# A change to a kernel

A Trainium2 kernel in Tile. Each change is traced through the code before it is run; then its result is given, and at the end why.

## The inputs

From the reference program:

~~~python
D_MODEL = 1024
BATCH = 1
SEQ = 512
DEPTH = 2
MEM_LEN = 256
HEAD_DIM = 64
N_CONV_GROUPS = 6
CONV_CH = N_CONV_GROUPS * HEAD_DIM
CONV_WIDTH = 31
N_Q_HEADS = 6
N_KV_HEADS = 2
SWA_Q = N_Q_HEADS * HEAD_DIM
SWA_KV = N_KV_HEADS * HEAD_DIM
WINDOW = 128
BLOCK = 128
N_MEM_HEADS = 4
MEM_W = N_MEM_HEADS * HEAD_DIM
D_MIX = CONV_CH + SWA_Q + MEM_W
D_IN = 2 * CONV_CH + SWA_Q + 2 * SWA_KV + MEM_W
D_FF = 2816
ROPE_THETA = 10000.0
EPS = 1e-6
kernel_name = "hymba_style_conformer_swa_memory_macaron"
_drawn_inputs = setup_inputs
def setup_inputs(seed: int = 0) -> dict:
    key = jax.random.key(seed)
    ks = iter(jax.random.split(key, 32))
    f32 = jnp.float32
    def w(shape, fan_in):
        return jax.random.normal(next(ks), shape, f32) * (fan_in ** -0.5)
    def gain(shape):
        return 1.0 + 0.02 * jax.random.normal(next(ks), shape, f32)
    def bias(shape):
        return 0.02 * jax.random.normal(next(ks), shape, f32)
    L = DEPTH
    x = jax.random.normal(next(ks), (BATCH, SEQ, D_MODEL), f32)
    mem = jax.random.normal(next(ks), (BATCH, MEM_LEN, D_MODEL), f32)
    positions = jnp.broadcast_to(jnp.arange(SEQ, dtype=jnp.int32)[None, :], (BATCH, SEQ))
    return {
        "x": x,
        "mem": mem,
        "positions": positions,
        "ffn1_norm": gain((L, D_MODEL)),
        "ffn1_w1": w((L, D_MODEL, D_FF), D_MODEL),
        "ffn1_w3": w((L, D_MODEL, D_FF), D_MODEL),
        "ffn1_w2": w((L, D_FF, D_MODEL), D_FF),
        "mix_norm": gain((L, D_MODEL)),
        "w_in": w((L, D_MODEL, D_IN), D_MODEL),
        "conv_w": w((L, CONV_WIDTH, CONV_CH), CONV_WIDTH),
        "conv_b": bias((L, CONV_CH)),
        "conv_ln_g": gain((L, CONV_CH)),
        "conv_ln_b": bias((L, CONV_CH)),
        "swa_q_norm": gain((L, HEAD_DIM)),
        "swa_k_norm": gain((L, HEAD_DIM)),
        "swa_sinks": jax.random.normal(next(ks), (L, N_Q_HEADS), f32),
        "mem_norm": gain((L, D_MODEL)),
        "w_mem_kv": w((L, D_MODEL, 2 * MEM_W), D_MODEL),
        "mem_q_norm": gain((L, HEAD_DIM)),
        "mem_k_norm": gain((L, HEAD_DIM)),
        "w_out": w((L, D_MIX, D_MODEL), D_MIX),
        "ffn2_norm": gain((L, D_MODEL)),
        "ffn2_w1": w((L, D_MODEL, D_FF), D_MODEL),
        "ffn2_w3": w((L, D_MODEL, D_FF), D_MODEL),
        "ffn2_w2": w((L, D_FF, D_MODEL), D_FF),
        "final_norm": gain((L, D_MODEL)),
    }
def setup_inputs(seed=0):
    import zlib
    import numpy as np
    out = dict(_drawn_inputs(seed))
    spreads = {}
    factors = {'ffn1_norm': 4.298,
     'mix_norm': 4.484,
     'conv_ln_g': 4.572,
     'conv_ln_b': 5.1,
     'swa_q_norm': 8.0,
     'swa_k_norm': 8.0,
     'swa_sinks': 27.8,
     'mem_norm': 8.0,
     'mem_q_norm': 8.0,
     'mem_k_norm': 8.0,
     'ffn2_norm': 5.182,
     'conv_b': 2.765}
    for name, (base, spread) in spreads.items():
        noise = np.random.default_rng([zlib.crc32(name.encode()), seed]).standard_normal(out[name].shape)
        drawn = base * np.exp(spread * noise) if base else spread * noise
        out[name] = __import__('jax').numpy.asarray(drawn.astype(out[name].dtype))
    for name, factor in factors.items():
        out[name] = (out[name] * factor).astype(out[name].dtype)
    return out
~~~

## The kernel

This version passes the check below. Parts that the changes do not touch are left out, as marked.

~~~python
import math
from contextlib import ExitStack, nullcontext
import numpy as np
import concourse.bass as bass
import concourse.tile as tile
from concourse import mybir
from concourse._compat import with_exitstack
F32 = mybir.dt.float32
F32R = mybir.dt.float32r
I32 = mybir.dt.int32
AF = mybir.ActivationFunctionType
ALU = mybir.AluOpType
AX = mybir.AxisListType
ALL = slice(None)
P = 128
D = 1024
S = 512
L = 2
MEM = 256
KD = D // P
NT = S // P
FF = 2816
NF = FF // P
QUARTERS = ((0, 6), (6, 6), (12, 6), (18, 4))
CC = 3
TAPS = 31
PAD = TAPS - 1
CCH = 384
NH = 6
NM = 4
HD = 64
EPS = 1e-6
NEG = -1e30
HEADS = (0, 3, 1, 4, 2, 5)
N_FFN1, N_MIX, N_FFN2, N_FIN, N_MEM = range(5)
UNIT = 1024
NC_SMALL = CC * TAPS + 3 * CC
ROW = 4 * HD + NH
PI2 = 2.0 * math.pi
MAGIC = 12582912.0
EARLY = 48
ORDER = "c00 c01 q0 c10 q1 c11 Q0 q2 q3 Q1 c20 c21 Q2 v0 Q3 v1 V0 V1 g0 v2 V2 g1 v3 V3 a t0 t1 t2 s"
def cut(v, bits):
    m, e = math.frexp(v)
    return math.ldexp(math.floor(m * 2**bits), e - bits)
def parts(v):
    a = cut(v, 12)
    b = cut(v - a, 12)
    return a, b, float(np.float32(v - a - b))
@with_exitstack
def trunk(ctx: ExitStack, tc: tile.TileContext, xT, memT, pos, w1a, w3a, w2a, w1b, w3b, w2b,
          wconv, wqk, wvm, wmem, wout, gains, small, rows, consts, out):
    nc = tc.nc
    V, G, A, T = nc.vector, nc.gpsimd, nc.scalar, nc.tensor
    const = ctx.enter_context(tc.tile_pool(name="const", bufs=1))
    res = ctx.enter_context(tc.tile_pool(name="res", bufs=1))
    wst = ctx.enter_context(tc.tile_pool(name="wst", bufs=4))
    gp = ctx.enter_context(tc.tile_pool(name="gp", bufs=4))
    tmp = ctx.enter_context(tc.tile_pool(name="tmp", bufs=4))
    sml = ctx.enter_context(tc.tile_pool(name="sml", bufs=4))
    ps_mm = ctx.enter_context(tc.tile_pool(name="ps_mm", bufs=3, space=bass.MemoryType.PSUM))
    ps_ax = ctx.enter_context(tc.tile_pool(name="ps_ax", bufs=2, space=bass.MemoryType.PSUM))
    turn, tail = [0], [None]
    def queued():
        return tc.issue_after(tail[0].ins)
    def mm():
        turn[0] += 1
        return bank([P, S], "mm" if turn[0] % 4 else "cf")
    def bank(shape, tag):
        if tag == "mm":
            return ps_mm.tile(shape, F32, tag=tag, name=tag)
        return ps_ax.tile(shape, F32, tag=tag, name=tag, bufs=1 if tag == "cf" else 2)
    def tm(name, tag="t", bufs=None):
        return tmp.tile([P, S], F32, tag=tag, name=name, **({"bufs": bufs} if bufs else {}))
    def sm(n, name, tag="s", bufs=9):
        return sml.tile([P, 8], F32, tag=tag, name=name, bufs=bufs)[:, 0:n]
    def raw_tile(src, cols):
        raw = wst.tile([P, UNIT], F32, tag="raw", name="raw", bufs=3)
        nc.sync.dma_start(raw[:, 0:cols], src)
        return raw
    h = res.tile([P, KD, S], F32, name="h")
    gn = const.tile([P, L, 5, KD], F32, name="gn")
    nc.sync.dma_start(gn, gains)
    first = []
    for w in (w1a, w3a):
        first.append(wst.tile([P, UNIT], F32, tag="raw", name="raw", bufs=3))
# ... lines 87 to 94 left out
    cst = const.tile([P, P + 256 + 32], F32, name="cst")
# ... lines 96 to 99 left out
    par = const.tile([P, L, NC_SMALL], F32, name="par")
    nc.sync.dma_start(par, small)
    rw = const.tile([P, L, ROW], F32, name="rw")
    nc.sync.dma_start(rw, rows)
    posi = const.tile([P, NT], I32, name="posi")
    nc.sync.dma_start(posi, pos)
    onesq = const.tile([P, P], F32, name="onesq")
    V.memset(onesq, 1.0)
    nhalf = const.tile([P, 8], F32, name="nhalf")
    V.memset(nhalf, -0.5)
    ypad = const.tile([P, CC, PAD + S], F32, name="ypad")
# ... lines 111 to 113 left out
    nsink = const.tile([P, L, NH], F32, name="nsink")
    V.tensor_scalar(out=nsink, in0=rw[:, :, 4 * HD : 4 * HD + NH], scalar1=-1.0, scalar2=None, op0=ALU.mult)
    def split(hi, lo, x, on):
        A.activation(hi, x, AF.Copy)
        on.tensor_tensor(out=lo, in0=x, in1=hi.bitcast(F32), op=ALU.subtract)
    def split_by_dma(hi, lo, x, src):
        A.activation(hi, x, AF.Copy)
        A.activation(lo, x, AF.Copy, scale=-1.0)
        G.dma_start(lo, src, accum_op=ALU.add)
    def split_scaled(hi, lo, x, col):
        A.activation(hi, x, AF.Copy, scale=col)
        V.scalar_tensor_tensor(out=lo, in0=x, scalar=col, in1=hi.bitcast(F32), op0=ALU.mult, op1=ALU.subtract)
    def pair():
        return (wst.tile([P, UNIT], F32R, tag="whi", name="whi"), wst.tile([P, UNIT], F32R, tag="wlo", name="wlo"))
    def weights(src, cols, on, own=None):
        hi, lo = own or pair()
        if first:
            raw = first.pop(0)
            for c in halves:
                split(hi[:, c], lo[:, c], raw[:, c], V)
            return hi, lo
        raw = raw_tile(src, cols)
        if on is G:
            split_by_dma(hi[:, 0:cols], lo[:, 0:cols], raw[:, 0:cols], src)
        else:
            split(hi[:, 0:cols], lo[:, 0:cols], raw[:, 0:cols], on)
        return hi, lo
    def mm3(ps, a, b, first, last, **more):
        T.matmul(ps, a[0], b[0], start=first, stop=False, **more)
        T.matmul(ps, a[0], b[1], start=False, stop=False, **more)
        tail[0] = T.matmul(ps, a[1], b[0], start=False, stop=last, **more)
    def at(p, *idx):
        return tuple(x[idx] for x in p)
    def blk(k, n=P):
        return slice(k * n, (k + 1) * n)
    def project(ps, w, x):
        for k in range(KD):
            mm3(ps, at(w, ALL, blk(k)), at(x, ALL, k, ALL), k == 0, k == KD - 1)
    def rsq(v, n):
        r = sm(n, f"rsq{n}")
        G.tensor_tensor(out=r, in0=v, in1=nhalf[:, 0:n], op=ALU.pow)
        return r
    def col_sums(st, tag="cf"):
        ss = bank([P, 4], tag)
        for i, x in enumerate(st.sums):
            for t in range(st.n // P):
                tail[0] = T.matmul(ss[:, t : t + 1], x[:, blk(t)], onec, start=i == t == 0, stop=i == len(st.sums) - 1, skip_group_check=True)
        return ss
    def rms_cols(st, width, tag="cf"):
        ss, n = col_sums(st, tag), st.n // P
        v = sm(n, f"ms{n}")
        V.tensor_scalar(out=v, in0=ss[:, 0:n], scalar1=1.0 / width, scalar2=EPS, op0=ALU.mult, op1=ALU.add)
        return rsq(v, n)
    def spread(r):
        pr = bank([P, S], "pt")
        for t in range(NT):
            tail[0] = T.matmul(pr[:, blk(t)], r[:, t : t + 1].to_broadcast([P, P]), ident, start=True, stop=True)
        return pr
    def kept(pr, tag, on=A):
        R = res.tile([P, S], F32, tag=tag, name=tag)
        if on is A:
            A.activation(R, pr, AF.Copy)
        else:
            on.tensor_copy(R, pr)
        return R
    class Stat:
        def __init__(self, tag, n=S, on=None):
            self.sums, self.tag, self.n, self.on = [], tag, n, on
        def square(self, out, src, scale):
            if self.on:
                self.on.tensor_tensor(out=out, in0=src, in1=src, op=ALU.mult)
            else:
                A.activation(out, src, AF.Square, scale=scale)
        def add(self, src, scale=1.0, last=False):
            if not self.sums:
                self.sums.append(res.tile([P, S], F32, tag=self.tag, name=self.tag)[:, 0 : self.n])
                self.square(self.sums[0], src, scale)
                return
            sq = tm("sq", "sq", 2)[:, 0 : self.n]
            self.square(sq, src, scale)
            if last:
                self.sums.append(sq)
            else:
                V.tensor_tensor(out=self.sums[0], in0=self.sums[0], in1=sq, op=ALU.add)
    def operand():
        return (res.tile([P, KD, S], F32R, tag="xhi", name="xhi"), res.tile([P, KD, S], F32R, tag="xlo", name="xlo"))
    class Next:
        def __init__(self, gain, *stats):
            self.x, self.gain, self.stats = operand(), gain, stats
        def __call__(self, d):
            split_scaled(self.x[0][:, d, :], self.x[1][:, d, :], h[:, d, :], self.gain[:, d : d + 1])
            for s, scale in self.stats:
                s.add(h[:, d, :], 1.0 if scale is None else scale[:, d : d + 1])
    QW = 512
    QT = 256
    PLAIN = 4
    def normed(gain, R):
        n = [gp.tile([P, 2, S], F32, tag=("ghi", "glo")[i % 2], name="n") for i in range(KD // 2)]
        for k in range(KD):
            V.scalar_tensor_tensor(out=n[k // 2][:, k % 2], in0=h[:, k, :], scalar=gain[:, k : k + 1], in1=R, op0=ALU.mult, op1=ALU.mult)
        return n
    class Seven:
        def __init__(self, n):
            self.n = n
            self.m = {}
        def quarter(self, half, i, t):
            return self.n[2 * half + i][:, :, blk(t, QT)]
        def first(self):
            near = (res.tile([P, 3, 4, QT], F32R, tag="nsh", name="mh"), res.tile([P, 3, 4, QT], F32R, tag="nsl", name="ml"))
            for i, j in enumerate((1, 2, 6)):
                self.m[j] = at(near, ALL, i)
            self.plain(1, 0, 0)
            self.plain(2, 1, 0)
            f = self.sum((0, 1), (1, 1), ALU.subtract)
            self.sum(f, (0, 0), ALU.subtract, f)
            self.cut(6, f)
        def sum(self, a, b, op, out=None):
            out = tmp.tile([P, UNIT], F32, tag="g", name="msum", bufs=2) if out is None else out
            for i in range(2):
                z = out[:, blk(i, 512)].rearrange("p (k t) -> p k t", k=2)
                V.tensor_tensor(out=z, in0=self.quarter(a[0], i, a[1]) if isinstance(a, tuple) else z, in1=self.quarter(b[0], i, b[1]), op=op)
            return out
        def plain(self, j, half, t):
            for i in range(2):
                hi, lo = at(self.m[j], ALL, blk(i, 2))
                split(hi, lo, self.quarter(half, i, t), V)
        def cut(self, j, f):
            hi, lo = (x.rearrange("p k t -> p (k t)") for x in self.m[j])
            split(hi, lo, f, V)
        def rest(self):
            far = tuple(x.rearrange("p k (u t) -> p (k u) t", t=QT) for x in operand())
            for i, j in enumerate((3, 5, 7, 4)):
                self.m[j] = at(far, ALL, blk(i, 4))
            self.plain(3, 1, 1)
            self.cut(5, self.sum((0, 0), (0, 1), ALU.subtract))
            f = self.sum((1, 1), (0, 1), ALU.subtract)
            self.cut(7, f)
            self.sum(f, (0, 0), ALU.add, f)
            self.sum(f, (1, 0), ALU.subtract, f)
            self.cut(4, f)
    def gated_pair():
        return (gp.tile([P, 2, S], F32R, tag="ghi", name="ghi"), gp.tile([P, 2, S], F32R, tag="glo", name="glo"))
    def gated():
        p = gated_pair()
        return [at(p, ALL, i, ALL) for i in range(2)]
    def unit(x):
        p = pair()
        split(p[0], p[1], x, V)
        return p
    def up_pair(l, w13, f, M):
        raw = [raw_tile(w13[i][l, f], D) for i in range(2)]
        X = []
        for i in range(2):
            x = wst.tile([P, UNIT], F32, tag="aux", name="wsum", bufs=3)
# ... lines 268 to 270 left out
        z = wst.tile([P, UNIT], F32, tag="raw", name="raw", bufs=3)
# ... lines 272 to 275 left out
        x0, x1 = blk(0, QT), blk(1, QT)
        def product(ps, w, half, j, first=False):
            for k in range(4):
                mm3(ps, at(w, ALL, blk(4 * half + k)), at(M.m[j], ALL, k), first and k == 0, k == 3, skip_group_check=True)
        u, g = (tmp.tile([P, 2, S], F32, tag=t, name=t, bufs=n) for t, n in (("u", 1), ("g", 2)))
        part = [tm("part", "sq", 2) for _ in range(2)]
        to = (u, g)
        def add(out, a, b):
            V.tensor_tensor(out=out, in0=a, in1=b, op=ALU.add)
# ... lines 285 to 310 left out
        V.tensor_tensor(out=g, in0=g, in1=u, op=ALU.mult)
# ... lines 312 to 316 left out
    def ffn(l, w13, w2, x, sums, factors, last, at_product, aside=None):
        def up(f, i):
            ps = bank([P, S], "po" if 2 * f + i in (3, 4) else "mm")
            project(ps, weights(w13[i][l, f], 1024, V if f == 0 or f < 3 and l == 0 and w13[0] is w1a else G), x)
            return ps
        def gate(pp, R, u, g, hi, lo):
            V.tensor_tensor(out=u, in0=pp[0], in1=R, op=ALU.mult)
            A.activation(u, u, AF.Silu)
            V.tensor_tensor(out=g, in0=pp[1], in1=R, op=ALU.mult)
            V.tensor_tensor(out=g, in0=g, in1=u, op=ALU.mult)
            split(hi, lo, g, V)
# ... lines 328 to 338 left out
        M = Seven(normed(gain, R))
        with queued():
            for f in range(0, PLAIN, 2):
                u, v = (tmp.tile([P, 2, S], F32, tag=t, name=t, bufs=n) for t, n in (("u", 1), ("g", 2)))
# ... lines 343 to 350 left out
        for q, (f0, nf) in enumerate(QUARTERS):
# ... lines 352 to 355 left out
            begun = []
            def begin(d):
                w = weights(w2[l, d, :, f0 * P : (f0 + nf) * P], nf * P, V)
                ps = bank([P, S], "mm")
                for j in range(nf - 2):
                    mm3(ps, at(w, ALL, blk(j)), g[f0 + j], j == 0, False)
                begun.append((ps, w))
            for d in range(KD):
# ... lines 364 to 370 left out
                if not ahead:
                    last(d)
            if aside and not q:
                aside(added)
    cs = const.tile([P, NT, 32], F32, name="cs")
    sn = const.tile([P, NT, 32], F32, name="sn")
    def rope_tables():
# ... lines 378 to 380 left out
        def rnd(dst, src, mul):
            V.tensor_scalar(out=dst, in0=src, scalar1=mul, scalar2=MAGIC, op0=ALU.mult, op1=ALU.add)
            V.tensor_scalar(out=dst, in0=dst, scalar1=-MAGIC, scalar2=None, op0=ALU.add)
        def mad(dst, x, c, y):
            V.scalar_tensor_tensor(out=dst, in0=x, scalar=c, in1=y, op0=ALU.mult, op1=ALU.add)
        pf = sm(NT, "pf")
        V.tensor_copy(pf, posi)
        V.tensor_tensor(out=ang, in0=invf.unsqueeze(1).to_broadcast(n), in1=pf.unsqueeze(2).to_broadcast(n), op=ALU.mult)
        C = parts(PI2)
# ... lines 390 to 396 left out
        for x, unit in ((a0, 4096.0), (a1, 4096.0 * 1024.0)):
            Q = parts(math.fmod(unit, PI2))
# ... lines 399 to 406 left out
        def fold(dst, shift):
            V.tensor_scalar(out=dst, in0=r, scalar1=shift, scalar2=None, op0=ALU.add)
            rnd(k, dst, 1.0 / PI2)
            for c in C:
                mad(dst, k, -c, dst)
            V.tensor_scalar(out=dst, in0=dst, scalar1=3.1415925, scalar2=-3.1415925, op0=ALU.min, op1=ALU.max)
        fold(q, 0.0)
        fold(z, math.pi / 2)
        A.activation(sn, q, AF.Sin)
        A.activation(cs, z, AF.Sin)
    mT = res.tile([P, 2, MEM], F32, name="mT")
    mvn = res.tile([P, 2, NM, HD + 1], F32, name="mvn")
    G.memset(mvn[:, :, :, HD : HD + 1], 1.0)
    maskr = res.tile([P, P + 256], F32R, name="maskr")
    A.activation(maskr[:, 0:P], cst[:, 0:P], AF.Copy)
    A.activation(maskr[:, P : P + 256], cst[:, P : P + 256], AF.Copy, scale=-1.0)
    identr, maskr = maskr[:, 0:P], maskr[:, P : P + 256]
    rmem = const.tile([P, 2], F32, name="rmem")
    def heads(x):
        return x.rearrange("p (h e) -> p h e", e=HD)
    def head_scale(ps, col, n, out=None):
        sq = tm("hsq", "sq", 2)[:, 0 : n * HD]
        A.activation(sq, ps, AF.Square, scale=col)
        ss, v = sm(n, f"hs{n}"), sm(n, f"hv{n}")
        V.tensor_reduce(out=ss, in_=heads(sq), axis=AX.X, op=ALU.add)
        V.tensor_scalar(out=v, in0=ss, scalar1=1.0 / HD, scalar2=EPS, op0=ALU.mult, op1=ALU.add)
        if out is None:
            return rsq(v, n)
        G.tensor_tensor(out=out, in0=v, in1=nhalf[:, 0:n], op=ALU.pow)
    def per_head(x, r, n):
        V.tensor_tensor(out=heads(x), in0=heads(x), in1=r.unsqueeze(2).to_broadcast([P, n, HD]), op=ALU.mult)
    def row(l, i):
        return rw[:, l, i * HD : (i + 1) * HD]
    cg = res.tile([P, NT, 2, 2, 32], F32, name="cg")
    sg = res.tile([P, NT, 2, 2, 32], F32, name="sg")
    gmem = const.tile([P, HD], F32, name="gmem")
    def tables(l):
        n = [P, NT, 2, 32]
        for i in range(2):
            g = row(l, i).rearrange("p (s e) -> p s e", s=2)
            V.tensor_tensor(out=cg[:, :, i], in0=cs.unsqueeze(2).to_broadcast(n), in1=g.unsqueeze(1).to_broadcast(n), op=ALU.mult)
            for half, sign in ((0, -1.0), (1, 1.0)):
                V.scalar_tensor_tensor(out=sg[:, :, i, half], in0=sn, scalar=sign,
                                       in1=g[:, 1 - half : 2 - half, :].to_broadcast([P, NT, 32]), op0=ALU.mult, op1=ALU.mult)
        V.tensor_tensor(out=gmem, in0=row(l, 2), in1=row(l, 3), op=ALU.mult)
    def to_columns(dst, src, n, tag="pt"):
        pt = bank([P, n, P], tag)
        for c in range(n):
            tail[0] = T.transpose(pt[:, c, :], src[:, blk(c)], ident)
        if dst is not None:
            A.activation(dst, pt[:, 0 : dst.shape[1], :], AF.Copy)
        return pt
    def memory(l):
        st = Stat("st", MEM) if l == 0 else None
        pp = [bank([P, S], "cf"), bank([P, S], "mm")]
        for i in range(2):
            raw = raw_tile(memT[:, 4 * i : 4 * i + 4, :], 1024)
# ... lines 464 to 469 left out
            for n in range(2):
                w = weights(wmem[l, 2 * i + n], 1024, V)
                for t in range(2):
                    for j in range(2):
                        k = 2 * n + j
                        mm3(pp[t], at(m, ALL, slice(k * MEM + t * P, k * MEM + t * P + P)), at(w, ALL, blk(j, 512)),
                            not i and not k, i == 1 and k == 3)
        if st:
            V.tensor_copy(rmem, rms_cols(st, D, "mm"))
        for t in range(2):
            A.activation(mvn[:, t, :, 0:HD], heads(pp[t][:, 256:512]), AF.Copy, scale=rmem[:, t : t + 1])
            q = ypad[:, 2, PAD:][:, blk(t, 256)]
            A.activation(q, pp[t][:, 0:256], AF.Copy, scale=rmem[:, t : t + 1])
            r = head_scale(pp[t][:, 0:256], rmem[:, t : t + 1], NM)
            per_head(q, r, NM)
            V.tensor_tensor(out=heads(q), in0=heads(q), in1=gmem.unsqueeze(1).to_broadcast([P, NM, HD]), op=ALU.mult)
            A.activation(mT[:, :, blk(t)], to_columns(None, q, 2, "mm"), AF.Copy, scale=HD**-0.5)
    def prepare(l, after):
        with tc.issue_after(after.ins):
            if l == 0:
                rope_tables()
            tables(l)
        memory(l)
    def mixer(l, x, st, last):
        o = CC * TAPS
        conv_w = par[:, l, 0:o].rearrange("p (c j) -> p c j", c=CC)
        conv_b, ln_g, ln_b = (par[:, l, o + i * CC : o + (i + 1) * CC] for i in range(3))
        sink = rw[:, l, 4 * HD : 4 * HD + NH]
        here = res.tile([P, 3 * 1024], F32, tag="nsh", name="here")
        there = res.tile([P, 3 * 1024], F32, tag="nsl", name="there")
        qT = here[:, 0:1536].rearrange("p (c s) -> p c s", c=CC)
        kT = here[:, 1536:2048]
        vn = here[:, 2048 : 2048 + NT * 2 * (HD + 1)].rearrange("p (t i e) -> p t i e", t=NT, i=2)
        qmT = there[:, 0:1024].rearrange("p (i s) -> p i s", i=2)
        cv = there[:, 1024:2560].rearrange("p (c s) -> p c s", c=CC)
        G.memset(vn[:, :, :, HD : HD + 1], 1.0)
        scratch = [wst.tile([P, UNIT], F32, tag="aux", name=f"aux{i}", bufs=3) for i in range(3)]
        uu = tmp.tile([P, 2, S], F32, tag="u", name="uu", bufs=1)
        query = [tmp.tile([P, 2, S], F32, tag="g", name="query", bufs=2) for _ in range(2)]
        rings = {"pr": [uu[:, 0], uu[:, 1], tm("pr", "pr", 1)], "ptb": [scratch[0][:, blk(i, S)] for i in range(2)],
                 "yn": [scratch[1][:, blk(i, CCH)] for i in range(2)], "cv": [scratch[2][:, blk(i, S)] for i in range(2)]}
        def ring(name):
            r = rings[name]
            r.append(r.pop(0))
            return r[-1]
        R, rc = None, const.tile([P, NT], F32, tag="rc", name="rc")
        ww = {}
        def spare():
            return tuple(z.rearrange("p i s -> p (i s)") for z in gated_pair())
        biased, raised = {}, {}
        def conv_half(c, i):
            nonlocal R
            ps = mm()
            with queued():
                project(ps, weights(wconv[l, c, i], 1024, V if c + i < 2 else G), x)
            if c == 0:
                with queued():
                    if i == 0:
                        V.tensor_copy(rc, rms_cols(st, D))
                    else:
                        R = kept(spread(rc), "R", V)
            halves.append((c, i, ps))
            while halves and R is not None:
                gate(*halves.pop(0))
        halves = []
        def gate(c, i, ps):
            u = ypad[:, c, PAD:]
            if not i:
                V.tensor_tensor(out=u, in0=ps, in1=R, op=ALU.mult)
                return
            s = ring("cv")
            V.tensor_tensor(out=s, in0=ps, in1=R, op=ALU.mult)
            A.activation(s, s, AF.Sigmoid)
            V.tensor_tensor(out=u, in0=u, in1=s, op=ALU.mult)
        rq = const.tile([P, NT, 8], F32, tag="rq", name="rq")
        rm = const.tile([P, NT, NM], F32, tag="rm", name="rm")
        def queries(t):
            if not t:
                ww["q"] = [weights(wqk[l, i], 1024, G, spare()) for i in range(4)]
            ps = mm()
            with queued():
                for k in range(KD):
                    mm3(ps, at(x, ALL, k, blk(t)), at(ww["q"][k // 2], ALL, blk(k % 2, 512)), k == 0, k == KD - 1)
            q, q2 = query[t // 2][:, t % 2], uu[:, t % 2]
            A.activation(q, ps, AF.Copy, scale=rc[:, t : t + 1])
            head_scale(ps, rc[:, t : t + 1], 8, rq[:, t, :])
            qv, q2v = (z.rearrange("p (h s e) -> p h s e", s=2, e=32) for z in (q, q2))
            for i, (h0, n) in enumerate(((0, NH), (NH, 2))):
                for half in range(2):
                    G.tensor_tensor(out=q2v[:, h0 : h0 + n, half, :], in0=qv[:, h0 : h0 + n, 1 - half, :],
                                    in1=sg[:, t, i, half].unsqueeze(1).to_broadcast([P, n, 32]), op=ALU.mult)
            for i, (h0, n) in enumerate(((0, NH), (NH, 2))):
                z = heads(q)[:, h0 : h0 + n, :]
                V.tensor_tensor(out=z, in0=z, in1=cg[:, t, i].rearrange("p s e -> p (s e)").unsqueeze(1).to_broadcast([P, n, HD]),
                                op=ALU.mult)
            V.tensor_tensor(out=q, in0=q, in1=q2, op=ALU.add)
            per_head(q[:, CCH:], rq[:, t, NH:], 2)
        def query_columns(t):
            with queued():
                pt = to_columns(qT[:, :, blk(t)], query[t // 2][:, t % 2], 4)
            A.activation(kT[:, blk(t)], pt[:, CC, :], AF.Copy, scale=HD**-0.5)
        def values(t):
            if not t:
                ww["v"] = [weights(wvm[l, i], 768, V if i < 2 else G, spare()) for i in range(4)]
            ps = mm() if t < 2 else bank([P, S], "po")
            with queued():
                for k in range(KD):
                    mm3(ps[:, 0:CCH], at(x, ALL, k, blk(t)), at(ww["v"][k // 2], ALL, blk(k % 2, CCH)), k == 0, k == KD - 1)
            A.activation(vn[:, t, :, 0:HD], heads(ps[:, 256:CCH]), AF.Copy, scale=rc[:, t : t + 1])
            q = scratch[0][:, blk(t, 256)]
            A.activation(q, ps[:, 0:256], AF.Copy, scale=rc[:, t : t + 1])
            head_scale(ps[:, 0:256], rc[:, t : t + 1], NM, rm[:, t, :])
        def value_columns(t):
            with queued():
                to_columns(qmT[:, :, blk(t)], scratch[0][:, blk(t, 256)], 2)
        yy, y = [], []
        nmw, esw = (const.tile([P, NT, 2, CC], F32, tag=t, name=t) for t in ("nmw", "esw"))
        nmr = const.tile([P, NT, 2, 2], F32, tag="nmr", name="nmr")
        by_half = lambda z: z.rearrange("p (c i) -> p i c", i=2)
        sinks, nsinks = by_half(sink), by_half(nsink[:, l, :])
        def scored(kind, pairs):
            n = len(pairs)
            b, c = pairs[0]
            W = P if kind == "w" and not b else 2 * P
            pp = [mm()[:, 0 : n * W].rearrange("p (n k) -> p n k", n=n) for _ in range(2)]
            masked = kind == "w"
            with queued():
                if masked:
                    for ps in pp:
                        T.matmul(ps, identr, maskr[:, 256 - W : 256].unsqueeze(1).to_broadcast([P, n, W]), start=True, stop=False,
                                 skip_group_check=True)
                for z, (b, c) in enumerate(pairs):
                    for i in range(2):
                        e = blk(i, HD)
                        q, k = (qT[e, c, blk(b)], kT[e, (b + 1) * P - W : (b + 1) * P]) if masked else (qmT[e, c, blk(b)], mT[e, c, :])
                        tail[0] = T.matmul(pp[i][:, z, :], q, k, start=not masked, stop=True, skip_group_check=True)
            b, c = pairs[0]
            if not masked:
                for i in range(2):
                    V.tensor_reduce(out=nmr[:, b, i], in_=pp[i], axis=AX.X, op=ALU.max)
                biased[len(biased)] = V.scalar_tensor_tensor(out=nmr[:, b], in0=nmr[:, b], scalar=-1.0, in1=by_half(rm[:, b, :]),
                                                             op0=ALU.mult, op1=ALU.mult)
                return pp, W
            if n == 2 and c == 2:
                at_ = lambda x: x[:, b : b + 2, :, 2]
                each = lambda x, i: x[:, b : b + 2, i, 2]
                per = lambda x: x[:, :, 2].unsqueeze(1).to_broadcast([P, 2, 2])
                rr = rq[:, b : b + 2, 4:NH]
            else:
                at_ = lambda x: x[:, b, :, c : c + n]
                each = lambda x, i: x[:, b, i, c : c + n]
                per = lambda x: x[:, :, c : c + n]
                rr = by_half(rq[:, b, 0:NH])[:, :, c : c + n]
            for i in range(2):
                V.tensor_reduce(out=each(nmw, i), in_=pp[i], axis=AX.X, op=ALU.max)
            V.scalar_tensor_tensor(out=at_(nmw), in0=at_(nmw), scalar=-1.0, in1=rr, op0=ALU.mult, op1=ALU.mult)
            biased[len(biased)] = V.tensor_tensor(out=at_(nmw), in0=at_(nmw), in1=per(nsinks), op=ALU.min)
            G.tensor_tensor(out=at_(esw), in0=at_(nmw), in1=per(sinks), op=ALU.add)
            return pp, W
        def turned(kind, b, c, scores, W):
            pr = ring("pr").rearrange("p (i k) -> p i k", i=2)
            nm, rr = (nmw, rq) if kind == "w" else (nmr, rm)
            for i in range(2):
                n = 2 * c + i
                raised[kind, b] = A.activation(pr[:, i, 0:W], scores[i], AF.Exp, bias=nm[:, b, i, c : c + 1], scale=rr[:, b, n : n + 1])
            nk = W // P
            pt = bank([P, 2, 2, P], "pt")
            with queued():
                for i in range(2):
                    for j in range(nk):
                        tail[0] = T.transpose(pt[:, i, j, :], pr[:, i, blk(j)], ident)
            ptb = ring("ptb").rearrange("p (i j q) -> p i j q", i=2, j=2)
            A.activation(ptb[:, :, 0:nk, :], pt[:, :, 0:nk, :], AF.Copy)
            return ptb, nk
        def weighted(kind, b, c, ptb, nk, po):
            with queued():
                for i in range(2):
                    for j in range(nk):
                        v = vn[:, b - nk + 1 + j, i, :] if kind == "w" else mvn[:, j, 2 * c + i, :]
                        tail[0] = T.matmul(po[:, 2 * c + i, :], ptb[:, i, j, :], v, start=(j == 0), stop=(j == nk - 1))
        def scaled(kind, b, po):
            n = NH if kind == "w" else NM
            rd = sm(n, f"rd{n}", "a", 4)
            if kind == "w":
                e = esw[:, b]
                A.activation(e, e, AF.Exp)
                V.tensor_tensor(out=rd.rearrange("p (c i) -> p i c", i=2), in0=po[:, :, HD].rearrange("p (c i) -> p i c", i=2), in1=e, op=ALU.add)
                V.reciprocal(rd, rd)
            else:
                V.reciprocal(rd, po[:, :, HD])
            z = ring("yn")[:, 0 : n * HD]
            V.tensor_tensor(out=heads(z), in0=po[:, :, 0:HD], in1=rd.unsqueeze(2).to_broadcast([P, n, HD]), op=ALU.mult)
            return z
        def attended(kind, b, z):
            n = CC if kind == "w" else 2
            pt = bank([P, n, P], "pt")
            with queued():
                for c in range(n):
                    tail[0] = T.transpose(pt[:, c, :], z[:, blk(c)], ident)
            c = 0
            while c < n:
                k = CC + c + (0 if kind == "w" else CC)
                m = 2 - k % 2
                hi, lo = at(yy[k // 2], ALL, slice(k % 2, 2), blk(b))
                split(hi, lo, pt[:, c : c + m, :], V)
                c += m
        GROUPS = (("r", (0, 0), (0, 1)), ("r", (1, 0), (1, 1)), ("w", (0, 0), (0, 1), (0, 2)), ("w", (1, 0), (1, 1)), ("w", (2, 0), (2, 1)),
                  ("w", (1, 2), (2, 2)), ("r", (2, 0), (2, 1)), ("w", (3, 0), (3, 1)), ("w", (3, 2)), ("r", (3, 0), (3, 1)))
        begun = {}
        def begin(n):
            begun[n] = scored(GROUPS[n][0], GROUPS[n][1:])
        def attention():
            po, left, late, done = {}, {}, None, []
            for kind, *pairs in GROUPS:
                for b, c in pairs:
                    left[kind, b] = left.get((kind, b), 0) + 1
            def close():
                nonlocal late
                if late is None:
                    return
                kind, b, c, *x = late
                late = None
                if (kind, b) not in po:
                    po[kind, b] = bank([P, NH if kind == "w" else NM, HD + 1], "po")
                weighted(kind, b, c, *x, po[kind, b])
                left[kind, b] -= 1
                if not left[kind, b]:
                    done.append((kind, b, scaled(kind, b, po[kind, b])))
            s = begun[0]
            yy.extend([gated_pair() for _ in range(KD // 2)][::-1])
            y.extend(at(p, ALL, i, ALL) for p in yy for i in range(2))
            for n, (kind, *pairs) in enumerate(GROUPS):
                ready = list(done)
                done.clear()
                nxt_s = None
                if n + 1 < len(GROUPS):
                    if n + 1 not in begun:
                        begin(n + 1)
                    nxt_s = begun[n + 1]
                for z, (b, c) in enumerate(pairs):
                    x = turned(kind, b, c, [ps[:, z, :] for ps in s[0]], s[1])
                    close()
                    late = (kind, b, c, *x)
                s = nxt_s
                for r in ready:
                    attended(*r)
            close()
            for r in done:
                attended(*r)
        def taps(c):
            V.tensor_scalar(out=cv[:, c, :], in0=ypad[:, c, 0:S], scalar1=conv_w[:, c, 0:1], scalar2=conv_b[:, c : c + 1],
                            op0=ALU.mult, op1=ALU.add)
            for j in range(1, TAPS):
                n = c * TAPS + j - EARLY
                with tc.issue_after(biased[min(n // 2, len(GROUPS) - 1)].ins) if n >= 0 else nullcontext():
                    V.scalar_tensor_tensor(out=cv[:, c, :], in0=ypad[:, c, j : j + S], scalar=conv_w[:, c, j : j + 1],
                                           in1=cv[:, c, :], op0=ALU.mult, op1=ALU.add)
        def swish():
            s1 = ring("cv")
            G.tensor_tensor(out=s1, in0=cv[:, 0, :], in1=cv[:, 1, :], op=ALU.add)
            G.tensor_tensor(out=s1, in0=s1, in1=cv[:, 2, :], op=ALU.add)
            pm = bank([P, S], "pt")
            T.matmul(pm, onesq, s1, start=True, stop=True)
            st = Stat("st")
            for c in range(CC):
                V.scalar_tensor_tensor(out=cv[:, c, :], in0=pm, scalar=-1.0 / CCH, in1=cv[:, c, :], op0=ALU.mult, op1=ALU.add)
                st.add(cv[:, c, :], last=c == CC - 1)
            RL = kept(spread(rms_cols(st, CCH)), "RL")
            for c in range(CC):
                s = ring("cv")
                V.tensor_tensor(out=s, in0=cv[:, c, :], in1=RL, op=ALU.mult)
                A.activation(s, s, AF.Silu, scale=ln_g[:, c : c + 1], bias=ln_b[:, c : c + 1])
                split(y[c][0], y[c][1], s, V)
        for step in ORDER.split():
            f = {"c": conv_half, "q": queries, "Q": query_columns, "v": values, "V": value_columns, "g": begin, "a": attention,
                 "t": taps, "s": swish}[step[0]]
            f(*map(int, step[1:]))
        oo = []
        for d in range(KD):
            with tc.issue_after(raised["w", 2].ins):
                w = weights(wout[l, d, :, CCH:], 640, G if d < 4 else V)
            ps = bank([P, S], ("mm", "mm", "mm", "cf", "po", "po", "pt", "pt")[d])
            for n in range(5):
                mm3(ps, at(w, ALL, blk(n)), y[CC + n], n == 0, False)
            oo.append(ps)
        more = res.tile([P, 4, 2 * CCH], F32R, tag="nsh", name="whi")
        ours = [[tmp.tile([P, UNIT], F32R, tag="g", name="whi", bufs=2)[:, 0 : 2 * CCH] for _ in range(2)],
                [wst.tile([P, UNIT], F32R, tag="aux", name="whi", bufs=3)[:, 0 : 2 * CCH] for _ in range(2)],
                [more[:, 0], more[:, 1]], [more[:, 2], more[:, 3]]]
        for i, own in enumerate(ours):
            raw = wst.tile([P, UNIT], F32, tag="raw", name="raw", bufs=3)
            for j in range(2):
                nc.sync.dma_start(raw[:, blk(j, CCH)], wout[l, 2 * i + j, :, 0:CCH])
            A.activation(own[0], raw[:, 0 : 2 * CCH], AF.Copy)
            A.activation(own[1], raw[:, 0 : 2 * CCH], AF.Copy, scale=-1.0)
            for j in range(2):
                G.dma_start(own[1][:, blk(j, CCH)], wout[l, 2 * i + j, :, 0:CCH], accum_op=ALU.add)
        for d in range(KD):
            w = at(ours[d // 2], ALL, blk(d % 2, CCH))
            for n in range(CC):
                mm3(oo[d], at(w, ALL, blk(n)), y[n], False, n == CC - 1)
            V.tensor_tensor(out=h[:, d, :], in0=oo[d], in1=h[:, d, :], op=ALU.add)
            last(d)
    st = Stat("st")
    nxt = Next(gn[:, 0, N_FFN1], (st, None))
    for d in range(KD):
        st.on = G if d % 3 < 2 else None
        nxt(d)
    def stages(st, gain):
        def factors(r):
            return gain, kept(spread(r), "R"), lambda: None
        return lambda: rms_cols(st, D), factors
    for l in range(L):
        x, new = nxt.x, Stat("st")
        nxt = None
        def into(gain, *stats):
            def last(d):
                nonlocal nxt
                if d == 0:
                    nxt = Next(gain, *stats)
                nxt(d)
            return last
# ... lines 792 to 795 left out
        before, st = st, Stat("st")
# ... lines 797 to 799 left out
        if l + 1 < L:
            st2 = Stat("RL")
            gg = const.tile([P, KD], F32, name="gg")
            V.tensor_tensor(out=gg, in0=fin, in1=gn[:, l + 1, N_FFN1, :], op=ALU.mult)
            ffn(l, (w1b, w3b), w2b, nxt.x, sums, factors, into(gg, (st, None), (st2, fin)), 1)
            def sums(st=st, st2=st2):
                rf = rms_cols(st, D)
                ss = col_sums(st2)
                v, r2 = sm(NT, "v2"), sm(NT, "r2")
                V.tensor_tensor(out=v, in0=rf, in1=rf, op=ALU.mult)
                V.tensor_tensor(out=v, in0=ss, in1=v, op=ALU.mult)
                V.tensor_scalar(out=v, in0=v, scalar1=1.0 / D, scalar2=EPS, op0=ALU.mult, op1=ALU.add)
                V.tensor_tensor(out=r2, in0=rsq(v, NT), in1=rf, op=ALU.mult)
                return rf, r2
            def factors(r, gg=gg, fin=fin):
                R = kept(spread(r[1]), "R")
                def after():
                    RF = kept(spread(r[0]), "RL")
                    for d in range(KD):
                        V.scalar_tensor_tensor(out=h[:, d, :], in0=h[:, d, :], scalar=fin[:, d : d + 1], in1=RF, op0=ALU.mult, op1=ALU.mult)
                return gg, R, after
        else:
            def last(d):
                st.add(h[:, d, :], last=d == KD - 1)
            ffn(l, (w1b, w3b), w2b, nxt.x, sums, factors, last, 1)
            pr = spread(rms_cols(st, D))
            for d in range(KD):
                V.scalar_tensor_tensor(out=h[:, d, :], in0=h[:, d, :], scalar=fin[:, d : d + 1], in1=pr, op0=ALU.mult, op1=ALU.mult)
                nc.sync.dma_start(out[:, d, :], h[:, d, :])
def _laid_out(i):
# ... lines 830 to 839 left out
    w = f("w_in")
    o = np.cumsum([0, CCH, CCH, CCH, P, P, 256])
    ua, ug, q, k, v, qm = (w[:, :, o[n] : o[n + 1]] for n in range(6))
    a["wconv"] = np.stack([ua, ug]).reshape(2, L, KD, P, CC, P).transpose(1, 4, 0, 3, 2, 5).reshape(L, CC, 2, P, D)
    q = q.reshape(L, D, NH, HD)[:, :, list(HEADS)].reshape(L, D, CCH)
    def rows2(m):
        n = m.shape[-1]
        return m.reshape(L, 4, 2, P, n).transpose(0, 1, 3, 2, 4).reshape(L, 4, P, 2 * n)
# ... lines 848 to 850 left out
    wo = f("w_out")
    sw = wo[:, CCH : 2 * CCH].reshape(L, NH, HD, D)[:, list(HEADS)].reshape(L, CCH, D)
    wo = np.concatenate([wo[:, :CCH], sw, wo[:, 2 * CCH :]], 1)
    a["wout"] = wo.reshape(L, KD, P, KD, P).transpose(0, 3, 2, 1, 4).reshape(L, KD, P, D)
    g = np.stack([f(n) for n in ("ffn1_norm", "mix_norm", "ffn2_norm", "final_norm", "mem_norm")], 1)
    a["gains"] = g.reshape(L, 5, KD, P).transpose(3, 0, 1, 2)
    c3 = lambda n: f(n).reshape(L, CC, P).transpose(2, 0, 1)
    cw = f("conv_w").reshape(L, TAPS, CC, P).transpose(3, 0, 2, 1).reshape(P, L, CC * TAPS)
    a["small"] = np.concatenate([cw, c3("conv_b"), c3("conv_ln_g"), c3("conv_ln_b")], -1)
    r = np.concatenate([f("swa_q_norm"), f("swa_k_norm"), f("mem_q_norm"), f("mem_k_norm"), f("swa_sinks")[:, list(HEADS)]], -1)
    a["rows"] = np.broadcast_to(r, (P, L, ROW))
    qi, kj = np.arange(P)[:, None] + P, np.arange(2 * P)[None]
    band = (qi - kj >= 0) & (qi - kj < P)
    invf = (10000.0 ** (-np.arange(0, HD, 2) / HD)).astype(np.float32)
    a["consts"] = np.concatenate([np.eye(P), np.where(band, 0.0, -NEG), np.broadcast_to(invf, (P, 32))], 1).astype(np.float32)
    return {n: np.ascontiguousarray(v) for n, v in a.items()}
def kernel(**inputs):
    import concourse.bacc as bacc
    from concourse.bass_utils import run_bass_kernel_spmd
    nc = bacc.Bacc("TRN2", target_bir_lowering=False, num_devices=1)
    laid = _laid_out(inputs)
    args = {n: nc.dram_tensor(f"in_{n}", a.shape, mybir.dt.from_np(a.dtype), kind="ExternalInput").ap() for n, a in laid.items()}
    out = nc.dram_tensor("out_0", (P, KD, S), F32, kind="ExternalOutput").ap()
    with tile.TileContext(nc, schedule_with_timeline_sim=True) as tc:
        trunk(tc, out=out, **args)
    r = run_bass_kernel_spmd(nc, [{f"in_{n}": a for n, a in laid.items()}], core_ids=[0])
    got = r.results[0]["out_0"]
    return np.ascontiguousarray(got.transpose(2, 1, 0)).reshape(1, S, D)
~~~

## The check

Each version is built for the chip and then run in the instruction-level simulator with its race detector on. The run must end, and the outputs must be finite and agree with the reference within bounds. A version can fail by a data race, a semaphore race, a deadlock, NaN or inf, wrong values, a read of memory that it has not written, or a refusal by the build. The simulator fills memory that was never written with NaN and refuses most reads of bytes that still belong to an earlier tile. Tile gives a tile its slot at its first write; tiles of one tag take their slots in the order in which the code first writes them, while other ready work may be reordered; a deadlock over slots is found when the kernel is built.

## Change 1, to the kernel above

~~~diff
--- before.py
+++ after.py
@@ -38,8 +38,9 @@
 ROW = 4 * HD + NH
 PI2 = 2.0 * math.pi
 MAGIC = 12582912.0
-EARLY = 48
-ORDER = "c00 c01 q0 c10 q1 c11 Q0 q2 q3 Q1 c20 c21 Q2 v0 Q3 v1 V0 V1 g0 v2 V2 g1 v3 V3 a t0 t1 t2 s"
+ORDER = "c00 c01 q0 c10 q1 c11 Q0 q2 q3 Q1 c20 c21 Q2 v0 Q3 v1 V0 V1 g0 g1 v2 v3 V2 a t0 t1 t2 s"
+EARLY = 58
+LATER = (4, 4, 3, 3, 3, 3, 3, 3, 3, 3)
 def cut(v, bits):
     m, e = math.frexp(v)
     return math.ldexp(math.floor(m * 2**bits), e - bits)
@@ -564,10 +565,11 @@
                                 op=ALU.mult)
             V.tensor_tensor(out=q, in0=q, in1=q2, op=ALU.add)
             per_head(q[:, CCH:], rq[:, t, NH:], 2)
+        keyed = []
         def query_columns(t):
             with queued():
                 pt = to_columns(qT[:, :, blk(t)], query[t // 2][:, t % 2], 4)
-            A.activation(kT[:, blk(t)], pt[:, CC, :], AF.Copy, scale=HD**-0.5)
+            keyed.append(A.activation(kT[:, blk(t)], pt[:, CC, :], AF.Copy, scale=HD**-0.5))
         def values(t):
             if not t:
                 ww["v"] = [weights(wvm[l, i], 768, V if i < 2 else G, spare()) for i in range(4)]
@@ -631,7 +633,7 @@
             nm, rr = (nmw, rq) if kind == "w" else (nmr, rm)
             for i in range(2):
                 n = 2 * c + i
-                raised[kind, b] = A.activation(pr[:, i, 0:W], scores[i], AF.Exp, bias=nm[:, b, i, c : c + 1], scale=rr[:, b, n : n + 1])
+                raised[kind, b, c] = A.activation(pr[:, i, 0:W], scores[i], AF.Exp, bias=nm[:, b, i, c : c + 1], scale=rr[:, b, n : n + 1])
             nk = W // P
             pt = bank([P, 2, 2, P], "pt")
             with queued():
@@ -674,7 +676,7 @@
                 split(hi, lo, pt[:, c : c + m, :], V)
                 c += m
         GROUPS = (("r", (0, 0), (0, 1)), ("r", (1, 0), (1, 1)), ("w", (0, 0), (0, 1), (0, 2)), ("w", (1, 0), (1, 1)), ("w", (2, 0), (2, 1)),
-                  ("w", (1, 2), (2, 2)), ("r", (2, 0), (2, 1)), ("w", (3, 0), (3, 1)), ("w", (3, 2)), ("r", (3, 0), (3, 1)))
+                  ("w", (1, 2), (2, 2)), ("r", (2, 0), (2, 1)), ("r", (3, 0), (3, 1)), ("w", (3, 0), (3, 1)), ("w", (3, 2)))
         begun = {}
         def begin(n):
             begun[n] = scored(GROUPS[n][0], GROUPS[n][1:])
@@ -695,33 +697,55 @@
                 left[kind, b] -= 1
                 if not left[kind, b]:
                     done.append((kind, b, scaled(kind, b, po[kind, b])))
-            s = begun[0]
+            for d in range(2):
+                with tc.issue_after(keyed[2].ins):
+                    out_weights(d)
             yy.extend([gated_pair() for _ in range(KD // 2)][::-1])
             y.extend(at(p, ALL, i, ALL) for p in yy for i in range(2))
             for n, (kind, *pairs) in enumerate(GROUPS):
                 ready = list(done)
                 done.clear()
-                nxt_s = None
-                if n + 1 < len(GROUPS):
-                    if n + 1 not in begun:
-                        begin(n + 1)
-                    nxt_s = begun[n + 1]
+                final = n + 1 == len(GROUPS)
+                if final:
+                    for r in ready:
+                        attended(*r)
+                    ready = []
+                elif n + 1 not in begun:
+                    begin(n + 1)
+                if n in (3, 5):
+                    with tc.issue_after(raised[GROUPS[n - 1][0], *GROUPS[n - 1][-1]].ins):
+                        out_weights(len(out_w))
                 for z, (b, c) in enumerate(pairs):
-                    x = turned(kind, b, c, [ps[:, z, :] for ps in s[0]], s[1])
+                    x = turned(kind, b, c, [ps[:, z, :] for ps in begun[n][0]], begun[n][1])
                     close()
                     late = (kind, b, c, *x)
-                s = nxt_s
+                    if not n and not z:
+                        value_columns(3)
                 for r in ready:
                     attended(*r)
+            out_rows(0, MEMORY)
             close()
+            out_rows(1, MEMORY)
+            out_rows(2, MEMORY)
             for r in done:
                 attended(*r)
+        OWN, MEMORY = range(CC), range(CC, 5)
+        oo, out_w = [], []
+        def out_weights(d):
+            out_w.append(weights(wout[l, d, :, CCH:], 640, G if d < 4 else V))
+        def out_rows(d, rows):
+            if d == len(oo):
+                oo.append(bank([P, S], ("mm", "mm", "mm", "cf", "po", "po", "pt", "pt")[d]))
+            with queued():
+                for n in rows:
+                    mm3(oo[d], at(out_w[d], ALL, blk(n)), y[CC + n], n == CC, False)
         def taps(c):
             V.tensor_scalar(out=cv[:, c, :], in0=ypad[:, c, 0:S], scalar1=conv_w[:, c, 0:1], scalar2=conv_b[:, c : c + 1],
                             op0=ALU.mult, op1=ALU.add)
             for j in range(1, TAPS):
                 n = c * TAPS + j - EARLY
-                with tc.issue_after(biased[min(n // 2, len(GROUPS) - 1)].ins) if n >= 0 else nullcontext():
+                group = sum(n >= sum(LATER[:g]) for g in range(1, len(LATER)))
+                with tc.issue_after(biased[group].ins) if n >= 0 else nullcontext():
                     V.scalar_tensor_tensor(out=cv[:, c, :], in0=ypad[:, c, j : j + S], scalar=conv_w[:, c, j : j + 1],
                                            in1=cv[:, c, :], op0=ALU.mult, op1=ALU.add)
         def swish():
@@ -744,14 +768,10 @@
             f = {"c": conv_half, "q": queries, "Q": query_columns, "v": values, "V": value_columns, "g": begin, "a": attention,
                  "t": taps, "s": swish}[step[0]]
             f(*map(int, step[1:]))
-        oo = []
         for d in range(KD):
-            with tc.issue_after(raised["w", 2].ins):
-                w = weights(wout[l, d, :, CCH:], 640, G if d < 4 else V)
-            ps = bank([P, S], ("mm", "mm", "mm", "cf", "po", "po", "pt", "pt")[d])
-            for n in range(5):
-                mm3(ps, at(w, ALL, blk(n)), y[CC + n], n == 0, False)
-            oo.append(ps)
+            if d == len(out_w):
+                out_weights(d)
+            out_rows(d, OWN if d < 3 else (*MEMORY, *OWN))
         more = res.tile([P, 4, 2 * CCH], F32R, tag="nsh", name="whi")
         ours = [[tmp.tile([P, UNIT], F32R, tag="g", name="whi", bufs=2)[:, 0 : 2 * CCH] for _ in range(2)],
                 [wst.tile([P, UNIT], F32R, tag="aux", name="whi", bufs=3)[:, 0 : 2 * CCH] for _ in range(2)],
~~~

### Trace

1. The hunks, in order.
 - Constants: `ORDER` has `g0 g1 v2 v3 V2 a`, without `V3`. `EARLY` is 58, and `LATER` has ten entries.
 - `query_columns` records its `kT` copy in `keyed`.
 - `raised` is keyed by (kind, b, c).
 - `GROUPS`: the ("r", 3) group moves from place 9 to place 7.
 - `attention`: calls `out_weights` (tags raw, whi, wlo), `value_columns(3)` (pt, scratch[0], qmT) and `out_rows` (mm banks, y[6], y[7]). The final group attends first.
 - `taps`: the edge target is computed from `LATER`.
 - Final loop: fills in the remaining weights and rows; `oo` is now created before the steps run.

2. PSUM tags. mm has 3, cf 1, pt 2 and po 2, which is 8 banks. Turns of `mm()` per mixer: c00 1, c01 2, q0 3, c10 4 (cf), q1 5, c11 6, q2 7, q3 8 (cf), c20 9, c21 10, v0 11, v1 12 (cf), g0 13 and 14, g1 15 and 16 (cf). v2 and v3 use `bank([P, S], "po")`, so moving g1 before v2 leaves the turn numbers alone. Group n takes 13+2n and 14+2n, and group 9 takes 31 and 32 (cf). The mixer total of 32 is a multiple of 4, so layer 1 starts at the same phase.

3. Can g1 block? Turn 15 reuses the slot of v0's tile (11), and turn 16 that of v1's (12). Their readers are the activations and `head_scale`, traced earlier. Group 2 needs turns 17 and 18, in the slots of 13 and 14. It is begun at n=1, after both `turned` calls of group 0. No circle forms.

4. Are the data of g1 present? `scored` reads `qmT[e, c, blk(1)]` and `rm[:, 1, :]`. V1 and v1 precede g1. For group 7, `qmT` block 3 comes from `value_columns(3)` at n=0 and `rm[:, 3]` from v3; `begin(7)` runs at n=6. Present.

5. Does the late `value_columns(3)` read overwritten bytes? It reads `scratch[0][:, blk(3, 256)]`, columns 768 to 1023. The "ptb" ring is the same tile in halves: the first `ring("ptb")` returns columns 0 to 511, the second 512 to 1023. The call sits under `if not n and not z`, after the first `turned` only. That one overwrote columns 0 to 511, which V0 and V1 had already read. The second `turned` writes 512 to 1023 after V2 and V3 are traced, so it is a tracked write after read. The position is exactly tight, and right.

6. The yn ring (2 slots) under the new group order. r0 is scaled in group 1 (slot 0) and attended in group 2. r1 is scaled in group 2 (slot 1) and attended in 3. w0 is scaled in 3 (slot 0) and attended in 4. w1 is scaled in 5 (slot 1) and attended in 6. w2 is scaled in 6 (slot 0) and attended in 7. r2 is scaled in 7 (slot 1) and attended in 8. r3 is scaled in 8 (slot 0) and attended at the top of 9. w3 is scaled at the last `close()` (slot 1). No slot is rewritten before its transposes are traced.

7. po slots. v2 and v3 take both and are read before `a`. Then r0, r1 and w0 come in turn. w1 and w2 overlap (groups 3 to 6), w1 closes inside group 5, and w2 closes at the first pair of group 6. Then r2, r3 and w3 follow one after the other. At most two are open. ptb and pr: each `turned` is followed by the close of the one before, so two ptb halves suffice.

8. Is y[6], y[7] complete at `out_rows(0, MEMORY)`? Group 8's first close finishes (r, 3, 1), and `done` then holds r3. At n=9 `final` is true, and `attended` runs on it before the last `turned`. r0, r1 and r2 are attended in groups 2, 3 and 8. For "r", k = 6 and m = 2, so one split fills both rows. y[3..5] of block 3 come from the last `attended(*r)`, and `OWN` rows are only read after swish.

9. Accumulation. `mm3(oo[d], at(out_w[d], ALL, blk(n)), y[CC + n], n == CC, False)`: MEMORY = 3, 4 starts at n=3. OWN = 0, 1, 2 never starts. For d ≥ 3 the tuple is (3, 4, 0, 1, 2), which starts at 3, its first entry. Each row is used once, and the stop is still in the conv-row loop. The PSUM page of the Trainium skill says a start clears the written bits of its whole bank in the written quadrants. oo[0..2] each own a whole bank, and swish takes only pt and cf, so no other start lands in between.

10. Banks for the early rows. oo[0], oo[1] and oo[2] need the mm slots of turns 29, 30 and 31. Their readers are the reduces and the Exps of groups 8 and 9, all traced before `out_rows(0, MEMORY)`. The `queued()` chain puts out_rows(0) before the last `weighted`, but out_rows(0) waits on nothing from that one. No mm request occurs in taps or swish. oo[3] takes cf after `rms_cols` in swish; po and pt follow for 4 to 7.

11. whi and wlo slots (4). Are more than four pairs held? out_w gets d=0 and 1 at the start, 2 at n=3, and 3 at n=5: four exactly. v and q weights use `spare()`, not `pair()`. The earlier holders c10 to c21 finish on their own. In the final loop `out_weights(4)` comes after `out_rows(0, OWN)`, the last reader of the first pair. raw has 3 slots, each released after its copies or subtract, none of which needs a later tile.

12. Edges. `keyed[2]` exists since Q0 to Q3 all run before `a`. `raised[GROUPS[n - 1][0], *GROUPS[n - 1][-1]]` is ("w", 0, 2) at n=3 and ("w", 2, 1) at n=5, both set in the group before. All point to earlier ACT instructions. The old key `raised["w", 2]` has no reader left. A starred index needs a recent Python; the printed lines do not settle its version.

13. Taps. n runs from -58 to 92-58 = 34. The prefix sums of LATER[:1..9] are 4, 8, 11, 14, 17, 20, 23, 26, 29. n=0 gives group 0, n=15 gives 4, and n=34 gives 9. `biased` has ten entries, 0 to 9. Each target is a Vector instruction traced before the taps, so edges only point backwards.

14. New `queued()` on the OWN rows. `tail[0]` is then swish's last spread matmul. It waits on taps and statistics, none of which needs a pair freed by OWN rows. `out_weights(4)` on V waits for out_rows(0, OWN), whose inputs (y[3..5], out_w[0]) are earlier. No loop closes.

15. gp slots. yy takes four pairs after v3, whose matmuls are the last readers of the `spare()` pairs. Moving v3 past g1 does not move it past `a`. No pool grows.

16. Weighing. No fault was found. The riskiest new access is the late read of `scratch[0]` columns 768 to 1023, closed by `if not n and not z: value_columns(3)` before the second ptb write. Next is the early MEMORY accumulation, closed by attending `ready` under `final`. What remains is scheduler behaviour over slots and the Python syntax. The forecast is a pass.

Verdict before the run: it passes the check (chance of passing: 88 in 100).

### Result

The version passed the check. It also gave the right result on a Trainium2 chip.

## Why change 1 passed

A near version deadlocked:

~~~text
DeadlockException: Deadlock detected!
Tile raw_5112 (needed by I-5113, InstDMACopy from kernel.py::80) is waiting for a slot of tag 'raw' (without tag= or offset=, a tile's tag is its name) of pool 'wst' (bufs=3); all of that tag's slots are held by raw_5046, raw_5068, raw_5090.
Tile whi_5044 (needed by I-5048, InstActivation from kernel.py::118) is waiting for a slot of tag 'whi' (without tag= or offset=, a tile's tag is its name) of pool 'wst' (bufs=4); all of that tag's slots are held by whi_4385, whi_4392, whi_4536, whi_4631.
[cut]
~~~

From that version to this one:

~~~diff
--- before.py
+++ after.py
@@ -677,5 +677,5 @@
                 c += m
         GROUPS = (("r", (0, 0), (0, 1)), ("r", (1, 0), (1, 1)), ("w", (0, 0), (0, 1), (0, 2)), ("w", (1, 0), (1, 1)), ("w", (2, 0), (2, 1)),
-                  ("r", (2, 0), (2, 1)), ("w", (1, 2), (2, 2)), ("r", (3, 0), (3, 1)), ("w", (3, 0), (3, 1)), ("w", (3, 2)))
+                  ("w", (1, 2), (2, 2)), ("r", (2, 0), (2, 1)), ("r", (3, 0), (3, 1)), ("w", (3, 0), (3, 1)), ("w", (3, 2)))
         begun = {}
         def begin(n):
~~~

The order in `GROUPS` is what most easily breaks. Tag "po" has 2 slots, and `close()` runs one pair late. Block 1 of "w" opens its po at the second close of group 3, and block 2 at the second close of group 4. Here group 5 is `("w", (1, 2), (2, 2))`. Its second close ends block 1, and the first close of group 6 ends block 2. Only then does `("r", (2, 0), (2, 1))` open its tile, so at most two are open.

In the near version "r" came at group 5. Its second close asks for a third po while both "w" tiles lack their c = 2 rows. Those rows are traced later, and `queued()` puts their matmuls behind the one that needs the slot. That circle cannot end.

The printed message shows only the jam behind it. The four held whi tiles are likely the pairs of `out_weights` for d = 0 to 3, which are freed only by the later `out_rows`. whi_5044 is likely d = 4. raw_5046, raw_5068 and raw_5090 then fill "raw", and raw_5112 is stuck. The po entry is likely in the part cut. What decides is the code's two po slots, together with the check's statement that tiles of one tag are first written in code order and the `queued()` edges that hold the freeing matmuls back.

The trace in hindsight. The forecast was right. Step 7 decided it: it counts the open po tiles under the new order and finds at most two, with w1 closing in group 5 and w2 at the first pair of group 6. The recount agrees, though the step does not say that the neighbouring order would need three. Step 13 is false at "n runs from -58": `for j in range(1, TAPS)` starts at 1, so n starts at 1 - 58 = -57. Its last value 34 and the prefix sums hold, and the verdict is untouched. Step 15 is false at "Moving v3 past g1": in the old `ORDER` v3 already stood after g1, and it is v2 that moves behind g1. Its conclusion holds, since v3 still comes before `a`. The pass settles step 12's doubt about the starred index and step 16's about the scheduler over slots. No step rested on left-out lines.

To carry over. When a change reorders attention groups whose accumulators stay open across groups and close one pair late, count the open PSUM tiles at every close against the tag's slots. Check also whether the matmul that frees a slot is queued behind the one that needs it.
